# Two-layer block with forgetting attention, latent attention, gated convolutional FFNs and modulation

A Trainium2 kernel in raw Bass, and a series of changes to it. Each change is traced through the code, then its result is given.

SP streams weight chunks into two raw slots; ACT copies each into wh and DVE subtracts to get wl, and w_hi, w_lo and mm count these steps and the finished chunks. PE sums three partial products per k tile into one of two PJ banks, which ACT and DVE drain and count in ev_a and ev_d. The two attentions run in steps of scores, exponentials with a subtracted maximum, transposes and a weighted sum per pair of heads. In the last attention steps out_fill already issues the first products of the output projection for the pairs that o_lo counts as ready, up to the bound in EARLY, and dense issues the rest. Semaphores alone order the engines.

## The inputs

The reference program's inputs, by name, type and shape:

~~~text
x: float32 [1, 512, 1024]
c: float32 [1, 1024]
ada_w: float32 [2, 2, 1024, 3072]
ada_b: float32 [2, 2, 3072]
fox_w_in: float32 [1, 1024, 3088]
fox_b_f: float32 [1, 16]
fox_w_o: float32 [1, 1024, 1024]
mla_w_a: float32 [1, 1024, 672]
mla_g_q: float32 [1, 384]
mla_g_kv: float32 [1, 256]
mla_w_uq: float32 [1, 384, 1536]
mla_w_ukv: float32 [1, 256, 2048]
mla_w_o: float32 [1, 1024, 1024]
ffn_w_in: float32 [2, 1024, 5632]
ffn_conv_w: float32 [2, 3, 5632]
ffn_conv_b: float32 [2, 5632]
ffn_w_out: float32 [2, 2816, 1024]
final_g: float32 [1024]
~~~

## The kernel

This version passes the check below. Parts that the changes do not touch are left out, as marked.

~~~python
from contextlib import ExitStack
import numpy as np
import concourse.bass as bass
from concourse import mybir
F32 = mybir.dt.float32
F32R = mybir.dt.float32r
BF16 = mybir.dt.bfloat16
ALU = mybir.AluOpType
ACT = mybir.ActivationFunctionType
AX = mybir.AxisListType
P = 128
D = 1024
DT = D // P
S = 512
QB = S // P
HEADS = 16
HD = 64
PAIRS = HEADS // 2
ROPE = 32
MQ = HD + ROPE
QR, KVR = 384, 256
QRT, KVRT = QR // P, KVR // P
FF = 2816
FFT = FF // P
DOWN_K = (8, 7, 7)
SUBS = 4
MODT = 3 * DT
EPS = 1e-6
FOX_SCALE = float(HD) ** -0.5
MLA_SCALE = float(MQ) ** -0.5
MASKED = -1.0e30
C_FOX = 0
C_FOXO = C_FOX + 3 * PAIRS
C_UP0 = C_FOXO + DT
C_DOWN0 = C_UP0 + 2 * FFT
C_MA = C_DOWN0 + 3 * DT
C_KR = C_MA + QRT + KVRT
C_MLA = C_KR + 1
C_MLAO = C_MLA + 2 * HEADS
C_UP1 = C_MLAO + DT
C_DOWN1 = C_UP1 + 2 * FFT
C_END = C_DOWN1 + 3 * DT
C_UP, C_DOWN = (C_UP0, C_UP1), (C_DOWN0, C_DOWN1)
T_FOX = 0
T_FOXO = T_FOX + 3 * PAIRS
T_UP0 = T_FOXO + DT
T_DOWN0 = T_UP0 + 2 * FFT
T_MA = T_DOWN0 + DT
T_KR = T_MA + QRT + KVRT
T_MLA = T_KR + 1
T_MLAO = T_MLA + 2 * HEADS
T_UP1 = T_MLAO + DT
T_DOWN1 = T_UP1 + 2 * FFT
T_UP, T_DOWN = (T_UP0, T_UP1), (T_DOWN0, T_DOWN1)
U_FOX, U_MLA = 0, HEADS * QB
FOX_TR = 2 * QB + 1
MLA_TR = QB + 1
R_FOX = 0
R_MLA = R_FOX + FOX_TR * PAIRS
P_MLA = 8 * PAIRS
V_MLA = PAIRS
N_SUB = (0, 1, 2, 5)
N_CKV, N_CQ, N_FINAL = 3, 4, 6
SSQ_TILES = (DT, DT, DT, KVRT, QRT, DT, DT)
SSQ_END = [sum(t + 1 for t in SSQ_TILES[:n + 1]) for n in range(len(SSQ_TILES))]
SQ_END = [sum(SSQ_TILES[:n + 1]) for n in range(len(SSQ_TILES))]
AW = 2 * D
GW = D // QB
GT = GW // P
GK = AW // D
BLOCKS = 4
BW = D // BLOCKS
BT = BW // P
GATE0 = DT // GK
A_LOADS = DT + DT // GK
NORM1_ADA = DT
UP_ADA = A_LOADS
UP_TILES = A_LOADS + DT // 2
NORM2_ADA = UP_ADA + UP_TILES
NORM5_ADA = NORM2_ADA + DT // 2
AFTER_SCALE = {1: 2}
AFTER_GATE = {0: 1, 2: 2}
UP_FLAT = UP_TILES // 4
LAST_FILL = (0, 4, 8, 11, 14, 17, 19, 20, 21, 22, 24, 33)
MLA_FILL = (0, 3, 7, 11, 15, 19, 22, 33, 33)
FOX_ADA = {(0, 1): -4, (0, 2): -3, (0, 3): -2, (0, 4): -1,
           (1, 1): 0, (1, 3): 1, (1, 5): 2, (1, 7): 3, (2, 1): 4, (2, 3): 5, (2, 5): 6, (2, 7): 7}
FOX_ADA_LOAD = {(0, 0): -2, (0, 1): -1, (0, 2): 0, (0, 3): 1,
                (1, 0): 2, (1, 2): 3, (1, 3): 4, (1, 5): 5, (2, 0): 6, (2, 2): 7, (2, 3): 8, (2, 5): 9}
V_C = 0
V_B = V_C + DT
V_GF = V_B + SUBS * MODT
V_GQ = V_GF + DT
V_GKV = V_GQ + QRT
V_ROWS = V_GKV + KVRT
def chunk_k(n):
    if C_MLA <= n < C_MLAO:
        return QRT if (n - C_MLA) % 2 == 0 else KVRT
    for base in C_DOWN:
        if base <= n < base + 3 * DT:
            return DOWN_K[(n - base) % 3]
    return DT
def slot_loads(n):
    if n == C_KR or (C_MLA <= n < C_MLAO and (n - C_MLA) % 2 == 0):
        return 3
    return 1
def slot_count(n):
    return 16 * sum(slot_loads(c) for c in range(n % 2, n + 1, 2))
def build(nc, x, c, ada_w, ada_b, fox_w_in, fox_b_f, fox_w_o, mla_w_a, mla_g_q, mla_g_kv,
          mla_w_uq, mla_w_ukv, mla_w_o, ffn_w_in, ffn_conv_w, ffn_conv_b, ffn_w_out, final_g,
          rope, out):
    with ExitStack() as ctx:
        def sb(name, shape, dt):
            return ctx.enter_context(nc.sbuf_tensor(name, shape, dt))
        def sem(name):
            return ctx.enter_context(nc.semaphore(name))
        xT = sb("xT", [P, DT, S], F32)
        with nc.sbuf_tensor("first_ada", [P, DT * 2 * D], F32) as room:
            first_ada = room
        with nc.sbuf_tensor("below", [P, 2 * DT * S + FFT * S + DT * S], F32):
            with nc.sbuf_tensor("soft", [P, 10 * S], F32) as room:
# ... lines 122 to 132 left out
        rows = sb("rows", [P, S + GW], F32)
        sel = sb("sel", [P, PAIRS, P], F32R)
        cum = sb("cum", [P, S], F32R)
        rope_sb = sb("rope_sb", [P, S], F32)
        ident = sb("ident", [P, P], F32)
        ident_b = sb("ident_b", [P, P], BF16)
# ... lines 139 to 144 left out
        csil = sb("csil", [P, DT], F32)
        eps = sb("eps", [P, 1], F32)
        early = sb("early", [P, 8], F32)
        bf_sb = sb("bf_sb", [HEADS, 1], F32)
        pick = sb("pick", [P, 2], F32)
# ... lines 150 to 154 left out
        def bank(name):
            return ctx.enter_context(nc.psum_tensor(name, [P, S], F32))
        PJ = [bank(f"pj{i}") for i in range(2)]
        SC = [bank(f"sc{i}") for i in range(2)]
        TR = [bank(f"tr{i}") for i in range(2)]
        OV = [bank(f"ov{i}") for i in range(2)]
        def tile(g, t):
            return g[:, t * S:(t + 1) * S] if isinstance(t, int) else g[:, bass.ds(t * S, S)]
# ... lines 163 to 174 left out
        def v32_half(j):
            return v32.rearrange("p (k d) -> p k d", d=P)[:, :, j * HD:(j + 1) * HD]
        f_raw = soft[:, 0:DT * HEADS].rearrange("p (t n) -> p t n", n=HEADS)
        f_wh = gh[:, (FFT - 2) * S:(FFT - 2) * S + DT * HEADS].rearrange("p (t n) -> p t n", n=HEADS)
# ... lines 179 to 183 left out
        def tr_half(bk):
            return TR[bk][:, 0:QB * HD].rearrange("p (k d) -> p k d", d=HD)
        def tr_at(u):
            return u if u == 0 else u + 1
        def fox_tr_at(u):
            return u if u < 2 else u + 1
        def rows_of(h):
            return slice(h * HD, (h + 1) * HD)
        def halves(w):
            return (2 * w, 2 * w + 1)
# ... lines 194 to 202 left out
        F_PSUM = OV[0]
        hpre = [tmp[:, 2 + i, :] for i in range(2)]
        sqb = [tmp[:, i, :] for i in range(2)]
        def first(i):
            return isinstance(i, int) and i == 0
# ... lines 208 to 211 left out
        def took_v(r):
            return (r + 6) // FOX_TR
        def mla_p(x):
            return x + 1 - (x + 4) // MLA_TR
        def mla_v(x):
            return (x + 4) // MLA_TR
        raw_in = [sem(f"raw_in{i}") for i in range(2)]
        w_hi = sem("w_hi")
        w_lo = sem("w_lo")
        mm = sem("mm")
        ev_a = sem("ev_a")
        ev_d = sem("ev_d")
        vec_in = sem("vec_in")
        conv_in = sem("conv_in")
        rest_in = sem("rest_in")
        rope_in = sem("rope_in")
        consts = sem("consts")
        pc = sem("pc")
        cols_t = sem("cols_t")
        cols_r = sem("cols_r")
        x_in = [sem(f"x_in{i}") for i in range(QB)]
        x_t = sem("x_t")
        x_e = sem("x_e")
        ada_in = [sem(f"ada_in{i}") for i in range(2)]
        ada_used = sem("ada_used")
        ada0_in = [sem(f"ada0_in{i}") for i in range(BLOCKS)]
        f_in = sem("f_in")
        f_hi = sem("f_hi")
        f_lo = sem("f_lo")
        f_mm = sem("f_mm")
        pick_ok = sem("pick_ok")
# ... lines 243 to 312 left out
        def _(sp):
            vec = stage[:, 0, :]
            for src, r0, n in ((c.rearrange("b (t q) -> (b t) q", q=P), V_C, DT),
# ... lines 316 to 318 left out
                               (mla_g_kv.rearrange("l (t q) -> (l t) q", q=P), V_GKV, KVRT)):
                sp.dma_start(vec[r0:r0 + n, :], src).then_inc(vec_in, 16)
            for t in range(QB):
                sp.dma_start(xs[t], x[0, t * P:(t + 1) * P, :]).then_inc(x_in[t], 16)
            def slot_free(n):
                if not isinstance(n, int) or n >= 2:
                    sp.wait_ge(w_hi, n - 1)
                    sp.wait_ge(w_lo, n - 1)
            def ada_load(n):
                k, g = divmod(n, A_LOADS)
                w = ada_w[(k + 1) // 2, (k + 1) % 2]
                if n >= 2 - GATE0:
                    sp.wait_ge(ada_used, n + (GATE0 - 1))
                if g < DT:
                    to, src = ada_w_sb[:, n % 2, :], w[g * P:(g + 1) * P, 0:2 * D]
                else:
                    k0 = (g - DT) * GK * P
                    to = ada_w_sb[:, n % 2, :].rearrange("p (t n) -> p t n", n=D)
                    src = w[k0:k0 + GK * P, 2 * D:3 * D].rearrange("(t p) n -> p t n", p=P)
                sp.dma_start(to, src).then_inc(ada_in[n % 2], 16)
            def load(n0, kt, src, c0=0, c1=P):
                sp.dma_start(raw[:, n0 % 2, 0:kt, c0:c1], src.rearrange("(t p) n -> p t n", p=P)
                             ).then_inc(raw_in[n0 % 2], 16)
            fox = fox_w_in[0]
            for b in range(BLOCKS):
                for h in range(2):
                    k0 = h * (DT // 2)
                    for side in range(2):
                        c0 = side * D + b * BW
                        sp.dma_start(first_w[:, b, k0:k0 + DT // 2, side, :],
                                     ada_w[0, 0][k0 * P:(k0 + DT // 2) * P, c0:c0 + BW].rearrange(
                                         "(t p) n -> p t n", p=P)).then_inc(ada0_in[b], 16)
                if b == 1:
                    sp.dma_start(f_raw[:, :, :], fox[:, 3 * D:3 * D + HEADS].rearrange("(t p) n -> p t n", p=P)
                                 ).then_inc(f_in, 16)
                    load(C_FOX, DT, fox[:, 0:P])
            load(C_FOX + 1, DT, fox[:, D:D + P])
            sp.dma_start(bf_sb[:, :], fox_b_f.rearrange("l h -> h l")).then_inc(rest_in, 16)
            sp.wait_ge(x_t, 2 * QB)
            ada_load(-GATE0)
            slot_free(C_FOX + 2)
            load(C_FOX + 2, DT, fox[:, 2 * D:2 * D + P])
            for l in range(2):
                for j in range(3):
                    sp.dma_start(taps_in[0:2 * FFT, 4 * l + j, :],
                                 ffn_conv_w[l, j].rearrange("(t q) -> t q", q=P)).then_inc(conv_in, 16)
                sp.dma_start(taps_in[0:2 * FFT, 4 * l + 3, :],
                             ffn_conv_b[l].rearrange("(t q) -> t q", q=P)).then_inc(conv_in, 16)
            ada_load(1 - GATE0)
            sp.dma_start(rope_sb[HD:P, :], rope).then_inc(rope_in, 16)
            for j in range(3, 6):
                slot_free(C_FOX + j)
                load(C_FOX + j, DT, fox[:, (j % 3) * D + (j // 3) * P:(j % 3) * D + (j // 3 + 1) * P])
            for i in range((PAIRS - 2) // 2):
                for j in range(6):
                    n = C_FOX + 6 * i + 6 + j
                    c0 = (j % 3) * D + (2 * i + 2 + j // 3) * P
                    slot_free(n)
                    load(n, DT, fox[:, c0:c0 + P])
                    if (i, j) in FOX_ADA_LOAD:
                        ada_load(FOX_ADA_LOAD[i, j])
            def dense(base, src):
                with sp.Fori(0, DT // 2) as i:
                    for j in range(2):
                        slot_free(i * 2 + (base + j))
                        load(base + j, DT, src[:, bass.ds(i * (2 * P) + j * P, P)])
            def mlp(l):
                def up(i, j):
                    slot_free(i * 2 + (C_UP[l] + j))
                    load(C_UP[l] + j, DT, ffn_w_in[l][:, bass.ds(i * P + j * FF, P)])
                bubble = NORM5_ADA if l else NORM1_ADA
                for n in range(4):
                    up(n // 2, n % 2)
                    if n >= 2:
                        ada_load(bubble + n)
                flat = 4
                if l == 0:
                    for n in range(UP_ADA, UP_ADA + 2):
                        ada_load(n)
                    flat = 4 + UP_TILES
                    for n in range(4, flat):
                        up(n // 2, n % 2)
                        ada_load(UP_ADA + n - 2)
                with sp.Fori(flat // 2, FFT) as i:
                    for j in range(2):
                        up(i, j)
                with sp.Fori(0, DT // 2) as i:
                    for j in range(6):
                        k0 = sum(DOWN_K[:j % 3]) * P
                        kt = DOWN_K[j % 3]
                        slot_free(i * 6 + (C_DOWN[l] + j))
                        load(C_DOWN[l] + j, kt,
                             ffn_w_out[l][k0:k0 + kt * P, bass.ds(i * (2 * P) + (j // 3) * P, P)])
            for n in range(DT):
                slot_free(C_FOXO + n)
                load(C_FOXO + n, DT, fox_w_o[0][:, n * P:(n + 1) * P])
            mlp(0)
            r0 = QR + KVR
# ... lines 417 to 424 left out
            slot_free(C_KR)
            load(C_KR, DT, mla_w_a[0][:, r0 - HD:r0 + ROPE], 0, MQ)
            load(C_KR, DT, mla_w_a[0][:, r0 + ROPE // 2:r0 + ROPE], MQ, MQ + ROPE // 2)
            load(C_KR, DT, mla_w_a[0][:, r0:r0 + ROPE // 2], MQ + ROPE // 2, P)
            with sp.Fori(0, HEADS) as i:
                slot_free(i * 2 + C_MLA)
                uq = mla_w_uq[0]
                load(C_MLA, QRT, uq[:, bass.ds(i * MQ, MQ)], 0, MQ)
                load(C_MLA, QRT, uq[:, bass.ds(i * MQ + (HD + ROPE // 2), ROPE // 2)], MQ, MQ + ROPE // 2)
                load(C_MLA, QRT, uq[:, bass.ds(i * MQ + HD, ROPE // 2)], MQ + ROPE // 2, P)
                slot_free(i * 2 + (C_MLA + 1))
                load(C_MLA + 1, KVRT, mla_w_ukv[0][:, bass.ds(i * P, P)])
            dense(C_MLAO, mla_w_o[0])
            mlp(1)
            for f in range(2):
                for t in range(QB):
                    sp.wait_ge(fin_e, QB * f + t + 1)
                    sp.dma_start(out[0, t * P:(t + 1) * P, f * S:(f + 1) * S], xs[t][:, f * S:(f + 1) * S]
                                 ).then_inc(out_s, 16)
            sp.wait_ge(out_s, 16 * 2 * QB)
        @block.gpsimd
        def _(pool):
            pool.memset(ident[:, :], 0.0).then_inc(pc, 1)
            pool.memset(ones[:, :], 1.0).then_inc(consts, 1)
            for j, n in enumerate((D, QR, KVR)):
                pool.memset(inv_n[:, j:j + 1], 1.0 / n).then_inc(consts, 1)
            pool.memset(eps[:, :], EPS).then_inc(consts, 1)
            pool.wait_ge(pc, 1)
            pool.affine_select(out=ident[:, :], in_=ident[:, :], compare_op=ALU.not_equal, fill=1.0,
# ... lines 454 to 460 left out
            pool.affine_select(out=mask_b[:, :], in_=mask_b[:, :], compare_op=ALU.is_ge, fill=MASKED,
                               base=0, pattern=[[-1, P]], channel_multiplier=1).then_inc(pc, 1)
            for part, row0 in enumerate((0, 32, HD + 1, HD + 33)):
                pool.wait_ge(pc, 7 + part)
                pool.affine_select(out=sel[:, :, :], in_=flags, compare_op=ALU.not_equal, fill=1.0,
                                   base=-row0, pattern=[[-2, PAIRS], [0, P]], channel_multiplier=1
                                   ).then_inc(pc, 1)
            pool.wait_ge(kr, 2)
            for row0 in (HD, MQ):
                pool.tensor_copy(k32(1)[row0:row0 + ROPE, :], k32(0)[HD:MQ, :]).then_inc(kr_twin, 1)
        @block.scalar
        def _(act):
            def split(n0, i=0, per=0):
                kt = chunk_k(n0)
                n = i * per + n0
                act.wait_ge(raw_in[n0 % 2], landed(n0, i, per))
                if per or n0 >= 2:
                    act.wait_ge(mm, n - 1)
                act.activation(wh[:, n0 % 2, 0:kt, :], raw[:, n0 % 2, 0:kt, :], ACT.Copy).then_inc(w_hi, 1)
            def norm(n):
                act.activation(early[:, n:n + 1], eps[:, 0:1], ACT.Sqrt)
                act.wait_ge(mean, n + 1)
                act.activation(stat[:, 0, :], OV[0][:, 0:QB], ACT.Sqrt, bias=eps[:, 0:1]).then_inc(dev, 1)
            def modulated(k):
                act.wait_ge(mod_ok, k)
                for kt in range(DT):
                    high(k, kt)
# ... lines 488 to 534 left out
                act.activation(q_tile(gh, par), PJ[pbank(0, par)][:, :], ACT.Copy, scale=FOX_SCALE
                               ).then_inc(ev_a, 1)
            def fox_k(n, par):
                act.wait_ge(mm, n + 1)
                act.activation(k_tile(gh, par), PJ[pbank(1, par)][:, :], ACT.Copy).then_inc(ev_a, 1)
            def fox_v(n, par):
                act.wait_ge(mm, n + 1)
                act.activation(vT[:, 0:S // 2], PJ[pbank(2, par)][:, 0:S // 2], ACT.Copy).then_inc(ev_a, 1)
            act.wait_ge(mm, C_FOX + 1)
            split(C_FOX + 2)
            fox_q(C_FOX, 0)
            act.wait_ge(fg_a, 1)
            act.activation(fga[3], fga[2], ACT.Exp, scale=-1.0).then_inc(fg_a, 1)
            act.wait_ge(fg_a, 2)
            act.activation(fga[4], fga[3], ACT.Ln, bias=ones[0:HEADS, 0:1]).then_inc(fg_a, 1)
            act.activation(early[:, 7:8], eps[:, 0:1], ACT.Exp)
            act.wait_ge(mm, C_FOX + 2)
            split(C_FOX + 3)
            fox_k(C_FOX + 1, 0)
            for j in range(2):
                act.wait_ge(fg_d, 6 + j)
                act.activation(cum[HD + 32 * j:HD + 32 * j + HEADS, :],
                               cum[32 * j:32 * j + HEADS, :].bitcast(F32), ACT.Copy).then_inc(cum_ok, 1)
            act.wait_ge(cols_t, 2)
            act.activation(conv[:, :, :, :], TR[1][:, 0:16 * FFT], ACT.Copy).then_inc(cols_r, 1)
            def mod_rows(k):
                act.wait_ge(ada_used, A_LOADS * (k - 1) + (DT + GATE0))
                act.activation(row_w, (OV[1] if k == 1 else SC[0])[:, :], ACT.Copy).then_inc(row_sb, 1)
            def gate_rows(k):
                act.wait_ge(ada_used, A_LOADS * k + GATE0)
                act.activation(row_g, (SC[1] if k else OV[1])[:, 0:GW], ACT.Copy).then_inc(gate_sb, 1)
            def exp(u, unit, b):
                nc_ = (b + 1) * P
                act.wait_ge(nmax_s, unit + 1)
                act.activation(prob[u % 4][:, 0:nc_], SC[u % 2][:, 0:nc_], ACT.Exp,
                               bias=nmax[:, u % 8:u % 8 + 1], accum_out=rsum[:, u % 8:u % 8 + 1]
                               ).then_inc(expd, 1)
# ... lines 572 to 578 left out
            def fox_step(i, w, fill, nxt):
                j, d = divmod(w, 4)
                R = i * (2 * FOX_TR) + R_FOX
# ... lines 582 to 605 left out
            for w in range(8):
                fox_step(0, w, True, None)
                if w == 5:
                    gate_rows(0)
            last = PAIRS // 2 - 1
            with act.Fori(1, last) as i:
                for w in range(8):
# ... lines 613 to 627 left out
            def dense(C, T, norm_n):
                def step(i, j, nxt):
                    if nxt is not None and j == 1:
                        residual(i * 2 + j, i * 2 + (T + j), norm_n, j)
                    split_after(C + j, i, 2, nxt)
                    if nxt is None or j == 0:
                        residual(i * 2 + j, i * 2 + (T + j), norm_n, j)
                with act.Fori(0, DT // 2 - 1) as i:
                    for j in range(2):
                        step(i, j, None)
                for j in range(2):
                    step(DT // 2 - 1, j, DT - 2)
            def mlp(l, norm_n):
                C, T = C_UP[l], T_UP[l]
# ... lines 642 to 651 left out
                if l == 0:
                    act.activation(early[:, 7:8], eps[:, 0:1], ACT.Silu)
                    for i in range(UP_FLAT):
                        for par in range(2):
# ... lines 656 to 666 left out
                C, T = C_DOWN[l], T_DOWN[l]
# ... lines 668 to 701 left out
            act.wait_ge(kr, 2)
            act.activation(k32(0)[MQ:P, :], k32(0)[HD:MQ, :], ACT.Copy).then_inc(ev_a, 1)
            split(C_KR + 2)
            def mla_nope(n_q, par):
# ... lines 706 to 708 left out
            def mla_take_v(n_kv):
                act.wait_ge(mm, n_kv + 1)
                act.activation(vT[0:HD, :], PJ[(T_MLA + 1) % 2][HD:P, :], ACT.Copy).then_inc(ev_a, 1)
            split_after(C_MLA, 0, 0, 0)
            mla_nope(C_MLA, 0)
            split_after(C_MLA + 1, 0, 0, 0)
            mla_take_v(C_MLA + 1)
            def mla_step(t, s, fill, nxt):
                j, b = s // QB, s % QB
                R = t * (2 * MLA_TR) + R_MLA
                n0 = C_MLA + 2 * (j + 1)
                v = turned_unit(t, s)
                if v is not None and v < 8:
                    r = MLA_TR * (v // QB) + tr_at(v % QB)
                    turned(v // QB % 2, v % QB, R + r, (R_MLA + r) % 2)
                if s < 8:
                    exp(s, t * 8 + (U_MLA + s), b)
                if b == 3 and s != 7 and not (first(t) and s == 3):
                    pair_take(t + (s // QB // 2 - 1), PAIRS)
                if fill and b == 1:
                    mla_nope(t * 4 + n0, 1 - j)
                if fill and b == 2:
                    split_after(n0, t, 4, nxt)
                if fill and b == 3:
                    act.wait_ge(tr_r, R + (MLA_TR * j + 2))
                    mla_take_v(t * 4 + (n0 + 1))
                    split_after(n0 + 1, t, 4, nxt)
# ... lines 736 to 754 left out
        def _(dve):
            def f32(ap):
                return ap.bitcast(F32)
            def split(n0, i=0, per=0):
                kt = chunk_k(n0)
                dve.wait_ge(w_hi, i * per + (n0 + 1))
                dve.tensor_tensor(wl[:, n0 % 2, 0:kt, :], raw[:, n0 % 2, 0:kt, :],
                                  f32(wh[:, n0 % 2, 0:kt, :]), ALU.subtract).then_inc(w_lo, 1)
# ... lines 763 to 834 left out
            dve.wait_ge(consts, 6)
            dve.tensor_tensor(pick[:, :], ident[:, 0:P:HD], ident[:, HD // 2:P:HD], ALU.add).then_inc(pick_ok, 1)
            block_shift_scale(0)
            dve.wait_ge(f_hi, 1)
# ... lines 839 to 843 left out
            dve.wait_ge(f_mm, 1)
            dve.wait_ge(rest_in, 16)
            dve.tensor_scalar(fga[0], F_PSUM[0:HEADS, :], bf_sb[:, 0:1], None, ALU.add).then_inc(fg_d, 1)
            dve.wait_ge(fg_d, 2)
# ... lines 848 to 853 left out
            def fox_k(n_tile, par):
                dve.wait_ge(ev_a, n_tile + 1)
                dve.tensor_tensor(k_tile(gl, par), PJ[pbank(1, par)][:, :], f32(k_tile(gh, par)), ALU.subtract
                                  ).then_inc(ev_d, 1)
# ... lines 858 to 890 left out
            def fox_step(i, w, fill, nxt):
                j, d = divmod(w, 4)
                R = i * (2 * FOX_TR) + R_FOX
# ... lines 894 to 914 left out
            for w in range(8):
                fox_step(0, w, True, None)
            last = PAIRS // 2 - 1
            with dve.Fori(1, last) as i:
                for w in range(8):
# ... lines 920 to 932 left out
            def dense(C, T, k, norm_n):
                def step(i, j, nxt):
                    if nxt is None or j == 0:
                        split_after(C + j, i, 2, nxt)
                    dve.wait_ge(mm, i * 2 + (C + j + 1))
                    residual(i * 2 + j, j, i * 2 + (T + j), (T + j) % 2, k, norm_n)
                    if nxt is not None and j == 1:
                        split_after(C + j, i, 2, nxt)
                dve.memset(ssq[:, :], 0.0).then_inc(ssq_s, 1)
                with dve.Fori(0, DT // 2 - 1) as i:
                    for j in range(2):
                        step(i, j, None)
                for j in range(2):
                    step(DT // 2 - 1, j, DT - 2)
            def mlp(l, k, norm_n):
                C, T = C_UP[l], T_UP[l]
# ... lines 949 to 981 left out
                C, T = C_DOWN[l], T_DOWN[l]
# ... lines 983 to 994 left out
                            split_after(C + j, i, 6, nxt)
                dve.memset(ssq[:, :], 0.0).then_inc(ssq_s, 1)
                with dve.Fori(0, DT // 2 - 1) as i:
                    down(i, None)
                down(DT // 2 - 1, 6 * (DT // 2 - 1))
            gate(0)
            dve.wait_ge(gate_ok, 1)
            dense(C_FOXO, T_FOXO, 0, 1)
            shift_scale(1)
            norm(1)
            modulated(1, 1)
            mlp(0, 1, 2)
            norm(2)
            modulated(2, 2)
            s0 = SSQ_END[N_CKV - 1]
            dve.wait_ge(rope_in, 16)
            dve.memset(ssq[:, :], 0.0).then_inc(ssq_s, 1)
            def latents_pre(n, norm_n, gcol):
                first_ = QRT if n == KVRT else 0
                dve.wait_ge(rb, norm_n + 1)
                for j in range(n):
                    dve.scalar_tensor_tensor(out=tmp[:, first_ + j, :], in0=tmp[:, first_ + j, :],
                                             scalar=cols[:, gcol + j:gcol + j + 1], in1=OV[1][:, :],
                                             op0=ALU.mult, op1=ALU.mult).then_inc(cn_pre, 1)
            def latents_lo(n, done):
                first_ = QRT if n == KVRT else 0
                for j in range(n):
                    to, hi = (ckv_tile(gl, j), ckv_tile(gh, j)) if n == KVRT else (hl[:, j, :], hh[:, j, :])
                    dve.wait_ge(cn_hi, done + j + 1)
                    dve.tensor_tensor(to, tmp[:, first_ + j, :], f32(hi), ALU.subtract).then_inc(cn_lo, 1)
            for j in range(QRT + KVRT):
# ... lines 1026 to 1044 left out
            dve.wait_ge(ssq_s, SSQ_END[N_CQ])
            dve.tensor_tensor(kt[0:ROPE, :], bk[HD:MQ, :], rope_sb[HD:MQ, :], ALU.mult).then_inc(kr, 1)
            dve.tensor_tensor(rope_sb[0:ROPE, :], bk[MQ:P, :], rope_sb[MQ:P, :], ALU.mult).then_inc(ev_d, 1)
            dve.wait_ge(ev_d, T_KR + 1)
            latents_pre(QRT, N_CQ, V_GQ)
            dve.wait_ge(kr, 1)
            dve.tensor_tensor(k32(0)[HD:MQ, :], kt[0:ROPE, :], rope_sb[0:ROPE, :], ALU.add).then_inc(kr, 1)
            latents_lo(QRT, KVRT)
            split(C_KR + 2)
            def mla_rotate(n_q, par):
                dve.wait_ge(mm, n_q + 1)
                dve.scalar_tensor_tensor(out=q32(par)[HD:P, :], in0=PJ[T_MLA % 2][HD:P, :], scalar=MLA_SCALE,
                                         in1=rope_sb[HD:P, :], op0=ALU.mult, op1=ALU.mult).then_inc(ev_d, 1)
            def mla_take_k(n_kv, par):
                dve.wait_ge(mm, n_kv + 1)
                dve.tensor_copy(k32(par)[0:HD, :], PJ[(T_MLA + 1) % 2][0:HD, :]).then_inc(ev_d, 1)
            shift_scale(3)
            split_after(C_MLA, 0, 0, 0)
# ... lines 1063 to 1065 left out
            def mla_step(t, s, fill, nxt):
                j, b = s // QB, s % QB
                R = t * (2 * MLA_TR) + R_MLA
                n0 = C_MLA + 2 * (j + 1)
                if s < 8:
                    maximum(s, t * 8 + (U_MLA + s), b)
                if s <= 8 and (s or not first(t)):
                    normalise(s - 1, t * 8 + (U_MLA + s - 1), (s - 1) % QB)
                if s < 8 and b == 3:
                    dve.wait_ge(tr_r, R + (MLA_TR * j + 2))
                    dve.tensor_copy(v32_half(j), tr_half((R_MLA + MLA_TR * j + 1) % 2)).then_inc(v_out, 1)
                if b == 3 and s != 7 and not (first(t) and s == 3):
                    pair_take(t + (s // QB // 2 - 1), PAIRS)
                if fill and b == 1:
                    mla_rotate(t * 4 + n0, 1 - j)
                if fill and b == 2:
                    mla_take_k(t * 4 + (n0 + 1), 1 - j)
                    split_after(n0, t, 4, nxt)
                if fill and b == 3:
                    split_after(n0 + 1, t, 4, nxt)
# ... lines 1086 to 1093 left out
            dve.wait_ge(gate_ok, 3)
            dense(C_MLAO, T_MLAO, 2, 5)
            norm(5)
            modulated(3, 5)
# ... lines 1098 to 1105 left out
        def _(pe):
# ... lines 1107 to 1119 left out
            def bank_free(tile_n):
                if not isinstance(tile_n, int) or tile_n >= 2:
                    pe.wait_ge(ev_a, tile_n - 1)
                    pe.wait_ge(ev_d, tile_n - 1)
# ... lines 1124 to 1138 left out
            def norm(n, col):
                pe.wait_ge(ssq_s, SSQ_END[n])
                for b in range(QB):
                    ins = pe.matmul(OV[0][:, b:b + 1], ssq[:, b * P:(b + 1) * P], inv_n[:, col:col + 1],
                                    start=True, stop=True)
                ins.then_inc(mean, 1)
            def norm_over(n, col, first_part):
                ada_part(first_part)
                norm(n, col)
                ada_part(first_part + 1)
                spread(n)
                for part in range(first_part + 2, first_part + DT // 2):
                    ada_part(part)
# ... lines 1152 to 1228 left out
            def q_product(kt):
                product(C_FOX, 0, 0, 3 * kt, 3 * kt + 3, h_h, h_l, PJ[T_FOX % 2])
            def taps():
                pe.wait_ge(conv_in, 16 * 8)
                for j in range(8):
                    ins = pe.transpose(TR[1][:, j * 2 * FFT:(j + 1) * 2 * FFT],
                                       taps_in[0:2 * FFT, j, :], ident[0:2 * FFT, 0:2 * FFT])
                ins.then_inc(cols_t, 1)
# ... lines 1237 to 1253 left out
            for kt in range(DT // 2):
                q_product(kt)
            block_rows(3)
            for kt in range(DT // 2, DT):
                pe.wait_ge(h_lo, kt + 1)
                f_product(kt)
                if kt == DT // 2 + 1:
                    turn_block(3)
                    q_product(kt - 1)
                    q_product(kt)
            for kt in range(DT - 2, DT):
                q_product(kt)
            for j in range(1, 3):
                bank_free(T_FOX + j)
                product(C_FOX + j, 0, 0, 0, 3 * DT, h_h, h_l, PJ[(T_FOX + j) % 2])
            taps()
            pe.wait_ge(cum_ok, 2)
            pe.wait_ge(pc, 11)
            def scores(u, unit, par, b):
                nc_ = (b + 1) * P
                sc = SC[u % 2][:, 0:nc_]
                pe_wait_used(unit)
                q = slice(b * P, (b + 1) * P)
                pe.matmul(sc, q32(par)[:, q], k32(par)[:, 0:nc_], start=True, stop=False)
                pe.matmul(SC[u % 2][:, b * P:nc_], ident_b[:, :], mask_b[:, :], start=False, stop=True
                          ).then_inc(score, 1)
            def pair_scores(unit, pair, par, b):
                nc_ = (b + 1) * P
                q = slice(b * P, nc_)
                pe_wait_used(unit)
                pe_wait_used(unit + 1)
# ... lines 1285 to 1309 left out
            def fox_free(r):
                if r >= 2:
                    if (r - 2) % FOX_TR == 2:
                        pe.wait_ge(v_out, took_v(r - 1))
                    else:
                        pe.wait_ge(p_out, took_p(r - 1))
            def pair_weighted(t, each, done_p=0, done_v=0):
                pe.wait_ge(p_out, t * 8 + (done_p + 8))
                pe.wait_ge(v_out, t * each + (done_v + each))
                for kb in range(QB):
                    for h in range(2):
                        o = pt_off(h, kb, kb)
                        ins = pe.matmul(OV[0][rows_of(h), kb * P:S],
                                        v32_half(h)[:, kb, :],
                                        soft[:, o:o + S - kb * P], start=kb == 0, stop=kb == QB - 1)
                        if kb == QB - 1:
                            ins.then_inc(pv, 1)
            EARLY = {C_FOXO: 3 * (DT - 1) + 12, C_MLAO: 3 * (DT - 1) + 12}
            def g_h(kt):
                return tile(gh, kt)
            def g_l(kt):
                return tile(gl, kt)
            def out_fill(C, T, done, each, lo, hi):
                for n in range(lo, min(hi, EARLY[C])):
                    j, at = divmod(n, 3 * (DT - 1))
                    if at == 0:
                        bank_free(T + j)
                    if at % 3 == 0:
                        pe.wait_ge(o_lo, done + each * (at // 3 + 1))
                    product(C + j, 0, 0, at, at + 1, g_h, g_l, PJ[(T + j) % 2])
            def fox_fill(i, j, a, e):
                n0 = C_FOX + 3 * (j + 1)
                for w in range(3):
# ... lines 1343 to 1348 left out
            def fox_step(i, w, fill, early):
                j, d = divmod(w, 4)
                R = i * (2 * FOX_TR) + R_FOX
# ... lines 1352 to 1356 left out
                if fill:
                    fox_fill(i, j, 18 * d, 18 * d + 9)
                if early is not None:
                    out_fill(C_FOXO, T_FOXO, 0, 1, LAST_FILL[early], LAST_FILL[early + 1])
                if w or not first(i):
                    for v in halves(w - 1):
                        fox_free(R + fox_turn(v))
                        turn(v, i * 16 + (U_FOX + v), R + fox_turn(v), fox_turn(v) % 2, v % 2, v % 8 // 2)
                if fill:
                    fox_fill(i, j, 18 * d + 9, 18 * d + 18)
                if (i, w) in FOX_ADA:
                    ada_part(FOX_ADA[i, w])
                if early is not None:
                    out_fill(C_FOXO, T_FOXO, 0, 1, LAST_FILL[early + 1], LAST_FILL[early + 2])
                if d == 0 and (w or not first(i)):
                    pair_weighted(i * 2 + j - 1, 1)
                if w == 8:
                    out_fill(C_FOXO, T_FOXO, 0, 1, LAST_FILL[10], LAST_FILL[11])
                if w < 8 and d == 1:
                    pe.wait_ge(ev_d, t0)
                    fox_free(R + (FOX_TR * j + 2))
                    for q in range(QB):
                        ins = pe.transpose(TR[FOX_TR * j % 2][:, q * P:(q + 1) * P],
                                           vT[:, q * P:(q + 1) * P], ident[:, :])
                    ins.then_inc(tr_r, 1)
            last = PAIRS // 2 - 1
            for i in range(last):
                for w in range(8):
                    fox_step(i, w, True, None)
            for w in range(9):
                fox_step(last, w, w < 4, 2 * (w - 4) if w >= 4 else None)
            def dense(C, T, heads_done):
                pe.wait_ge(o_lo, heads_done)
                for j, a in enumerate((3 * (DT - 1), EARLY[C] - 3 * (DT - 1))):
                    product(C + j, 0, 0, a, 3 * DT, g_h, g_l, PJ[(T + j) % 2])
                with pe.Fori(1, DT // 2) as i:
                    for j in range(2):
                        bank_free(i * 2 + (T + j))
                        product(C + j, i, 2, 0, 3 * DT, g_h, g_l, PJ[(T + j) % 2])
            def mlp(l):
                def up(i, js):
                    for j in js:
                        bank_free(i * 4 + (T_UP[l] + j))
                        product(C_UP[l] + j, i, 4, 0, 3 * DT, h_h, h_l, PJ[(T_UP[l] + j) % 2])
                two_tiles(C_UP[l], T_UP[l], DT * (2 * l + 1))
                if l == 0:
                    for n in range(2):
                        ada_part(UP_ADA + n)
                    for i in range(UP_FLAT):
                        for j in range(0 if i else 2, 4):
                            up(i, (j,))
                            ada_part(UP_ADA + 4 * i + j)
                            if j == 0 and i - 1 in AFTER_SCALE:
                                turn_scale(AFTER_SCALE[i - 1])
                            if j == 0 and i - 1 in AFTER_GATE:
                                turn_gate(AFTER_GATE[i - 1])
                else:
                    up(0, (2, 3))
                    turn_gate(3)
                with pe.Fori(UP_FLAT if l == 0 else 1, FFT // 2) as i:
                    up(i, range(4))
                with pe.Fori(0, DT // 2) as i:
                    for j in range(6):
                        k0 = sum(DOWN_K[:j % 3])
                        if j % 3 == 0:
                            bank_free(i * 2 + (T_DOWN[l] + j // 3))
                        pe.wait_ge(g_lo, FFT * l + k0 + DOWN_K[j % 3])
                        product(C_DOWN[l] + j, i, 6, 0, 3 * DOWN_K[j % 3], lambda kt: tile(gh, k0 + kt),
                                lambda kt: tile(gl, k0 + kt), PJ[(T_DOWN[l] + j // 3) % 2],
                                start=j % 3 == 0, stop=j % 3 == 2)
            turn_gate(0)
            dense(C_FOXO, T_FOXO, PAIRS)
            turn_scale(1)
            norm_over(1, 0, NORM1_ADA)
# ... lines 1431 to 1461 left out
            def mla_step(t, s, fill):
                j, b = s // QB, s % QB
                R = t * (2 * MLA_TR) + R_MLA
                n0 = C_MLA + 2 * (j + 1)
                t0 = t * 4 + (T_MLA + 2 * (j + 1))
                if fill:
                    for w, (a, e, rh, rl) in enumerate(((0, 9, uq_h, uq_l), (9, 15, ukv_h, ukv_l))):
                        lo, hi = max(6 * b, a), min(6 * b + 6, e)
                        if lo >= hi:
                            continue
                        if lo == a:
                            bank_free(t0 + w)
                        product(n0 + w, t, 4, lo - a, hi - a, rh, rl, PJ[(T_MLA + w) % 2])
                if s < 8:
                    if b == 0:
                        pe.wait_ge(ev_d, t0)
                    scores(s, t * 8 + (U_MLA + s), j, b)
                if b == 2 and s != 6 and not (first(t) and s == 2):
                    pair_weighted(t + (s // QB // 2 - 1), 2, P_MLA, V_MLA)
                v = turned_unit(t, s)
                if v is not None and v < 8:
                    x = MLA_TR * (v // QB) + tr_at(v % QB)
                    mla_free(t, x + (1 if b == 2 else 0))
                    turn(v, t * 8 + (U_MLA + v), R + x, (R_MLA + x) % 2, v // QB % 2, v % QB)
                if s < 8 and b == 2:
                    for q in range(QB):
                        ins = pe.transpose(TR[(R_MLA + MLA_TR * j + 1) % 2][:, q * HD:(q + 1) * HD],
                                           vT[0:HD, q * P:(q + 1) * P], ident[0:HD, 0:HD])
                    ins.then_inc(tr_r, 1)
            for s in range(8):
                mla_step(0, s, True)
            last = HEADS // 2 - 1
            with pe.Fori(1, last) as t:
                for s in range(8):
                    mla_step(t, s, True)
            for s in range(12):
                mla_step(last, s, s < QB)
                if s >= QB:
                    out_fill(C_MLAO, T_MLAO, PAIRS, 1, MLA_FILL[s - QB], MLA_FILL[s - QB + 1])
            dense(C_MLAO, T_MLAO, 2 * PAIRS)
            norm_over(5, 0, NORM5_ADA)
            mlp(1)
            norm(6, 0)
            spread(6)
            for f in range(2):
                pe.wait_ge(fin, 4 * (f + 1))
                for t in range(QB):
                    if 4 * f + t >= 2:
                        pe.wait_ge(fin_e, 4 * f + t - 1)
                    for q in range(4):
                        ins = pe.transpose(SC[t % 2][:, q * P:(q + 1) * P], xT[:, 4 * f + q, t * P:(t + 1) * P],
                                           ident[:, :])
                    ins.then_inc(fin_t, 1)
_INS = ['x', 'c', 'ada_w', 'ada_b', 'fox_w_in', 'fox_b_f', 'fox_w_o', 'mla_w_a', 'mla_g_q', 'mla_g_kv',
# ... lines 1516 to 1521 left out
def kernel(**inputs):
# ... lines 1523 to 1526 left out
    for name in _INS + ['rope']:
        a = rope_table() if name == 'rope' else np.ascontiguousarray(inputs[name])
        arrays[f"in_{name}_dram"] = a
        args.append(nc.dram_tensor(f"in_{name}_dram", a.shape, mybir.dt.from_np(a.dtype),
                                   kind="ExternalInput").ap())
    args.append(nc.dram_tensor("out_0_dram", (1, S, D), F32, kind="ExternalOutput").ap())
# ... lines 1533 to 1536 left out
~~~

## The check

Each version is built for the chip and then run in the instruction-level simulator with its race detector on. The run must end, and the outputs must be finite and agree with the reference within bounds. A version can fail by a data race (a PSUM bank conflict among them), a semaphore race, a deadlock, NaN or inf, wrong values, a read of memory that it has not written, or a refusal by the build. The simulator fills memory that was never written with NaN and refuses most reads of bytes that still belong to an earlier tile.

## Change 1, to the kernel above

~~~diff
--- before.py
+++ after.py
@@ -81,8 +81,7 @@
 AFTER_SCALE = {1: 2}
 AFTER_GATE = {0: 1, 2: 2}
 UP_FLAT = UP_TILES // 4
-LAST_FILL = (0, 4, 8, 11, 14, 17, 19, 20, 21, 22, 24, 33)
-MLA_FILL = (0, 3, 7, 11, 15, 19, 22, 33, 33)
+LAST_FILL = (0, 4, 8, 11, 14, 17, 20, 22, 24, 26, 28, 42)
 FOX_ADA = {(0, 1): -4, (0, 2): -3, (0, 3): -2, (0, 4): -1,
            (1, 1): 0, (1, 3): 1, (1, 5): 2, (1, 7): 3, (2, 1): 4, (2, 3): 5, (2, 5): 6, (2, 7): 7}
 FOX_ADA_LOAD = {(0, 0): -2, (0, 1): -1, (0, 2): 0, (0, 3): 1,
@@ -224,7 +223,6 @@
         vec_in = sem("vec_in")
         conv_in = sem("conv_in")
         rest_in = sem("rest_in")
-        rope_in = sem("rope_in")
         consts = sem("consts")
         pc = sem("pc")
         cols_t = sem("cols_t")
@@ -365,7 +363,7 @@
                 sp.dma_start(taps_in[0:2 * FFT, 4 * l + 3, :],
                              ffn_conv_b[l].rearrange("(t q) -> t q", q=P)).then_inc(conv_in, 16)
             ada_load(1 - GATE0)
-            sp.dma_start(rope_sb[HD:P, :], rope).then_inc(rope_in, 16)
+            sp.dma_start(rope_sb[HD:P, :], rope).then_inc(rest_in, 16)
             for j in range(3, 6):
                 slot_free(C_FOX + j)
                 load(C_FOX + j, DT, fox[:, (j % 3) * D + (j // 3) * P:(j % 3) * D + (j // 3 + 1) * P])
@@ -547,7 +545,6 @@
             act.activation(fga[3], fga[2], ACT.Exp, scale=-1.0).then_inc(fg_a, 1)
             act.wait_ge(fg_a, 2)
             act.activation(fga[4], fga[3], ACT.Ln, bias=ones[0:HEADS, 0:1]).then_inc(fg_a, 1)
-            act.activation(early[:, 7:8], eps[:, 0:1], ACT.Exp)
             act.wait_ge(mm, C_FOX + 2)
             split(C_FOX + 3)
             fox_k(C_FOX + 1, 0)
@@ -1007,7 +1004,7 @@
             norm(2)
             modulated(2, 2)
             s0 = SSQ_END[N_CKV - 1]
-            dve.wait_ge(rope_in, 16)
+            dve.wait_ge(rest_in, 32)
             dve.memset(ssq[:, :], 0.0).then_inc(ssq_s, 1)
             def latents_pre(n, norm_n, gcol):
                 first_ = QRT if n == KVRT else 0
@@ -1324,7 +1321,7 @@
                                         soft[:, o:o + S - kb * P], start=kb == 0, stop=kb == QB - 1)
                         if kb == QB - 1:
                             ins.then_inc(pv, 1)
-            EARLY = {C_FOXO: 3 * (DT - 1) + 12, C_MLAO: 3 * (DT - 1) + 12}
+            EARLY = {C_FOXO: 6 * (DT - 1), C_MLAO: 3 * (DT - 1) + 12}
             def g_h(kt):
                 return tile(gh, kt)
             def g_l(kt):
@@ -1495,9 +1492,9 @@
                 for s in range(8):
                     mla_step(t, s, True)
             for s in range(12):
+                if s >= QB:
+                    out_fill(C_MLAO, T_MLAO, PAIRS, 1, 5 * (s - QB), 5 * (s - QB + 1))
                 mla_step(last, s, s < QB)
-                if s >= QB:
-                    out_fill(C_MLAO, T_MLAO, PAIRS, 1, MLA_FILL[s - QB], MLA_FILL[s - QB + 1])
             dense(C_MLAO, T_MLAO, 2 * PAIRS)
             norm_over(5, 0, NORM5_ADA)
             mlp(1)
~~~

The change drops MLA_FILL and the early Exp call, enlarges LAST_FILL and the C_FOXO entry of EARLY, moves the MLA out_fill before mla_step, and signals the rope load on rest_in. Two things are to be checked: whether rest_in reaching 16 can only mean that the bf_sb load has landed, and whether out_fill and dense together issue every partial product of C_FOXO + 1 exactly once.

The bf_sb load ends in `.then_inc(rest_in, 16)`, and now the load into `rope_sb[HD:P, :]` ends in the same increment. DVE makes `dve.wait_ge(rest_in, 16)` and then reads `bf_sb[:, 0:1]` in the add into fga[0]. Between the two loads SP waits for x_t at 8 and, in `slot_free(C_FOX + 2)`, for w_hi and w_lo at 1. `ada_load(-GATE0)` and `ada_load(1 - GATE0)` wait for nothing, since -4 and -3 lie under `2 - GATE0`.

SP does not wait on rest_in between them, so both loads can be in flight. The Trainium skill's DMA page states that completion is not FIFO per issuing engine and that two transfers on one semaphore can fill each other's count. The rope load can therefore bring rest_in to 16 before bf_sb has landed. The later wait for 32 covers both loads; the wait for 16 names neither.

The products are complete: the fills chain from 0 to 42, and dense resumes C_FOXO + 1 at 42 - 21 = 21. The semaphore race on rest_in remains.

Verdict: it fails with a semaphore race.

Result: the version failed with a semaphore race.

~~~text
SemaphoreRace: DVE (I-2384) waits for semaphore $109 rest_in >= 16, which can be met by SP (I-80) (incremented it to 16) and also by SP (I-95) (incremented it to 32): on hardware the wait may pass after either.
~~~

## Change 2, to the kernel above

~~~diff
--- before.py
+++ after.py
@@ -81,8 +81,7 @@
 AFTER_SCALE = {1: 2}
 AFTER_GATE = {0: 1, 2: 2}
 UP_FLAT = UP_TILES // 4
-LAST_FILL = (0, 4, 8, 11, 14, 17, 19, 20, 21, 22, 24, 33)
-MLA_FILL = (0, 3, 7, 11, 15, 19, 22, 33, 33)
+LAST_FILL = (0, 4, 8, 11, 14, 17, 20, 22, 24, 26, 28, 42)
 FOX_ADA = {(0, 1): -4, (0, 2): -3, (0, 3): -2, (0, 4): -1,
            (1, 1): 0, (1, 3): 1, (1, 5): 2, (1, 7): 3, (2, 1): 4, (2, 3): 5, (2, 5): 6, (2, 7): 7}
 FOX_ADA_LOAD = {(0, 0): -2, (0, 1): -1, (0, 2): 0, (0, 3): 1,
@@ -547,7 +546,6 @@
             act.activation(fga[3], fga[2], ACT.Exp, scale=-1.0).then_inc(fg_a, 1)
             act.wait_ge(fg_a, 2)
             act.activation(fga[4], fga[3], ACT.Ln, bias=ones[0:HEADS, 0:1]).then_inc(fg_a, 1)
-            act.activation(early[:, 7:8], eps[:, 0:1], ACT.Exp)
             act.wait_ge(mm, C_FOX + 2)
             split(C_FOX + 3)
             fox_k(C_FOX + 1, 0)
@@ -1495,9 +1493,9 @@
                 for s in range(8):
                     mla_step(t, s, True)
             for s in range(12):
+                if s >= QB:
+                    out_fill(C_MLAO, T_MLAO, PAIRS, 1, 5 * (s - QB), 5 * (s - QB + 1))
                 mla_step(last, s, s < QB)
-                if s >= QB:
-                    out_fill(C_MLAO, T_MLAO, PAIRS, 1, MLA_FILL[s - QB], MLA_FILL[s - QB + 1])
             dense(C_MLAO, T_MLAO, 2 * PAIRS)
             norm_over(5, 0, NORM5_ADA)
             mlp(1)
~~~

The change gives LAST_FILL larger entries ending at 42, replaces MLA_FILL with steps of five products issued before mla_step, and removes the early Exp call. Two things are to be checked: whether the clamp by EARLY in out_fill makes the fills stop exactly where dense resumes, and whether each o_lo and bank_free wait of the moved MLA fill is met by work that PE has already issued.

out_fill runs `range(lo, min(hi, EARLY[C]))`, and 3 * (DT - 1) is 21, so n counts 21 products of chunk C and then those of C + 1. From w = 4 to 8 the ten LAST_FILL calls chain 0 to 28, and the `w == 8` line takes 28 to min(42, 33) = 33. dense resumes chunk C at 21 and C + 1 at 33 - 21 = 12. The MLA ranges run to 40, are cut at 33 and meet the same 12.

The MLA fills wait for o_lo at 8 + at // 3 + 1, at most 15, for n = 18 before step 7. That is seven pairs, and pair 6 went through pair_weighted in step 2 of `last`. bank_free(T_MLAO) before step 4 and bank_free(T_MLAO + 1) before step 8 need the last head's two tiles drained. Their 15 products go six to a step and end in step 2, where PE also issues the vT transposes that mla_take_v awaits on tr_r.

The larger LAST_FILL entries move bank_free(T_FOXO + 1), at n = 21, from w = 8 to w = 7. It asks for pair 7's v tile, whose products PE issued by w = 3 and whose vT it transposed at w = 5.

The dropped Exp wrote only early and raised no semaphore.

Verdict: it passes the check.

Result: the version passed the check.

## Change 3, on top of change 2

~~~diff
--- before.py
+++ after.py
@@ -546,6 +546,7 @@
             act.activation(fga[3], fga[2], ACT.Exp, scale=-1.0).then_inc(fg_a, 1)
             act.wait_ge(fg_a, 2)
             act.activation(fga[4], fga[3], ACT.Ln, bias=ones[0:HEADS, 0:1]).then_inc(fg_a, 1)
+            act.activation(early[:, 7:8], eps[:, 0:1], ACT.Exp)
             act.wait_ge(mm, C_FOX + 2)
             split(C_FOX + 3)
             fox_k(C_FOX + 1, 0)
@@ -1322,7 +1323,7 @@
                                         soft[:, o:o + S - kb * P], start=kb == 0, stop=kb == QB - 1)
                         if kb == QB - 1:
                             ins.then_inc(pv, 1)
-            EARLY = {C_FOXO: 3 * (DT - 1) + 12, C_MLAO: 3 * (DT - 1) + 12}
+            EARLY = {C_FOXO: 6 * (DT - 1), C_MLAO: 3 * (DT - 1) + 12}
             def g_h(kt):
                 return tile(gh, kt)
             def g_l(kt):
~~~

The change restores the early Exp call and raises the C_FOXO entry of EARLY from 33 to 42. Two things are to be checked: whether the LAST_FILL ranges reach the product at which dense resumes C_FOXO + 1, and whether the o_lo counts that out_fill waits for up to the new bound are reached without work PE issues later.

LAST_FILL holds (0, 4, 8, 11, 14, 17, 20, 22, 24, 26, 28, 42). The steps w = 4 to 8 of `last` take consecutive pairs of entries from 0 to 28, and the `w == 8` line takes 28 to 42, where `min(hi, EARLY[C])` is now 42 as well. Here n = 21 to 41 are products 0 to 20 of C_FOXO + 1. dense starts that chunk at 42 - 21 = 21 and runs to 24, so all 24 products are issued once. Chunk C_FOXO still gets 0 to 20 from the fills and 21 to 23 from dense.

The new products n = 33 to 41 wait for o_lo at 5, 6 and 7. PE has already waited for 7 in step w = 6, at n = 18, and pair 6 went through pair_weighted at w = 4, since i * 2 + j - 1 is 6 there. o_lo at 8, for pair 7, is asked for only by dense, after pair_weighted at w = 8.

The restored Exp writes early[:, 7:8] and increments nothing.

Verdict: it passes the check.

Result: the version passed the check.

## Change 4, on top of change 3

~~~diff
--- before.py
+++ after.py
@@ -81,7 +81,8 @@
 AFTER_SCALE = {1: 2}
 AFTER_GATE = {0: 1, 2: 2}
 UP_FLAT = UP_TILES // 4
-LAST_FILL = (0, 4, 8, 11, 14, 17, 20, 22, 24, 26, 28, 42)
+LAST_FILL = (0, 4, 8, 11, 14, 17, 19, 20, 21, 22, 24, 33)
+MLA_FILL = (0, 3, 7, 11, 15, 19, 22, 33, 33)
 FOX_ADA = {(0, 1): -4, (0, 2): -3, (0, 3): -2, (0, 4): -1,
            (1, 1): 0, (1, 3): 1, (1, 5): 2, (1, 7): 3, (2, 1): 4, (2, 3): 5, (2, 5): 6, (2, 7): 7}
 FOX_ADA_LOAD = {(0, 0): -2, (0, 1): -1, (0, 2): 0, (0, 3): 1,
@@ -546,7 +547,6 @@
             act.activation(fga[3], fga[2], ACT.Exp, scale=-1.0).then_inc(fg_a, 1)
             act.wait_ge(fg_a, 2)
             act.activation(fga[4], fga[3], ACT.Ln, bias=ones[0:HEADS, 0:1]).then_inc(fg_a, 1)
-            act.activation(early[:, 7:8], eps[:, 0:1], ACT.Exp)
             act.wait_ge(mm, C_FOX + 2)
             split(C_FOX + 3)
             fox_k(C_FOX + 1, 0)
~~~

The change puts back the earlier LAST_FILL ending at 33, defines MLA_FILL without using it in the printed code, and removes the early Exp call, leaving EARLY as it was. Two things are to be checked: whether later Exp activations are independent of the removed write to early, and whether the last LAST_FILL entry meets the product at which dense resumes C_FOXO + 1.

The removed activation wrote early[:, 7:8] and had no then_inc. exp reads SC and nmax, writes prob and rsum, waits for nmax_s and raises expd; early is none of its operands. The Trainium skill's ScalarE page says that a pass of the compiler back end puts a table load before every activation that needs one, so the later exponentials use the right set without that call.

LAST_FILL now ends in 21, 22, 24, 33. At w = 8 the fills run 21 to 22 and 22 to 24, and the `w == 8` line runs 24 to min(33, 42) = 33. EARLY still holds 42 for C_FOXO, so dense begins C_FOXO + 1 at 42 - 21 = 21. The values n = 33 to 41, which are products 12 to 20, are issued by neither.

q_product shows that k tile kt owns products 3 * kt to 3 * kt + 2, so k tiles 4, 5 and 6 are missing altogether. The PJ bank for output columns 128 to 255 sums 15 of its 24 products, and the residual receives wrong values.

Verdict: it gives wrong values.

Result: the version gave wrong values.

~~~text
output 0 (1, 512, 1024): relative error 3.724e-01 (under 2e-2 is asked for); farthest at (0, 114, 373): -8.156723976135254 for 7.178091526031494
~~~

## Change 5, to the kernel above

~~~diff
--- before.py
+++ after.py
@@ -1495,9 +1495,9 @@
                 for s in range(8):
                     mla_step(t, s, True)
             for s in range(12):
+                if s >= QB:
+                    out_fill(C_MLAO, T_MLAO, PAIRS, 1, 5 * (s - QB), 5 * (s - QB + 1))
                 mla_step(last, s, s < QB)
-                if s >= QB:
-                    out_fill(C_MLAO, T_MLAO, PAIRS, 1, MLA_FILL[s - QB], MLA_FILL[s - QB + 1])
             dense(C_MLAO, T_MLAO, 2 * PAIRS)
             norm_over(5, 0, NORM5_ADA)
             mlp(1)
~~~

The change issues the MLA out_fill before mla_step rather than after it, in steps of five products instead of the MLA_FILL ranges. Two things are to be checked: whether the ranges of five, clamped by EARLY, end exactly where dense resumes C_MLAO + 1, and whether the o_lo and bank_free waits now placed ahead of mla_step depend only on work PE has already issued.

For s = 4 to 11 the ranges are 0 to 5, 5 to 10 and so on up to 35 to 40. out_fill cuts each at EARLY[C_MLAO] = 33, so s = 10 issues 30 to 32 and s = 11 issues nothing. n = 0 to 20 are products 0 to 20 of C_MLAO, and n = 21 to 32 are products 0 to 11 of C_MLAO + 1. dense resumes them at 21 and at 33 - 21 = 12, so each chunk gets its 24 products once.

The o_lo waits are 8 + at // 3 + 1. Before steps 4, 5, 6 and 7 they reach 10, 12, 13 and 15; for C_MLAO + 1 they start over at 9. The count 15 covers pairs 0 to 6, and pair 6 went through pair_weighted in step 2 of `last`.

bank_free(T_MLAO) before step 4 and bank_free(T_MLAO + 1) before step 8 ask for the last head's two tiles. PE issues their 15 products in steps 0 to 2, and in step 2 also the vT transposes that mla_take_v awaits on tr_r.

Verdict: it passes the check.

Result: the version passed the check.

## Change 6, on top of change 5

~~~diff
--- before.py
+++ after.py
@@ -1370,8 +1370,6 @@
                     out_fill(C_FOXO, T_FOXO, 0, 1, LAST_FILL[early + 1], LAST_FILL[early + 2])
                 if d == 0 and (w or not first(i)):
                     pair_weighted(i * 2 + j - 1, 1)
-                if w == 8:
-                    out_fill(C_FOXO, T_FOXO, 0, 1, LAST_FILL[10], LAST_FILL[11])
                 if w < 8 and d == 1:
                     pe.wait_ge(ev_d, t0)
                     fox_free(R + (FOX_TR * j + 2))
~~~

The change removes the out_fill that PE issued from LAST_FILL[10] to LAST_FILL[11] after pair_weighted in the step with w == 8. Two things are to be checked: whether the remaining fills and dense together issue every product of C_FOXO + 1 into its PJ bank, and whether every wait on o_lo needed before dense reads gh and gl is still made.

In the step w = 8 early is 8, so the two remaining fills run LAST_FILL[8] = 21 to 22 and 22 to LAST_FILL[10] = 24. The removed line was the one that ran 24 to 33. With 3 * (DT - 1) = 21, the fills now issue products 0 to 20 of C_FOXO and only 0 to 2 of C_FOXO + 1. dense still computes its start from EARLY: 33 - 21 = 12 for the second chunk, and it runs to 24.

Products 3 to 11 of C_FOXO + 1 are issued nowhere. By q_product's ranges, 3 * kt to 3 * kt + 3, these are all three products of k tiles 1, 2 and 3. PJ[(T_FOXO + 1) % 2] holds a sum of 15 products instead of 24.

The waits are in order. The removed fill asked o_lo for 2, 3 and 4, and dense asks for PAIRS = 8 before it reads gh and gl; `bank_free(T + j)` at n = 21 is still made. So the run proceeds, and output columns 128 to 255 of the projection carry wrong values into the residual.

Verdict: it gives wrong values.

Result: the version gave wrong values.

~~~text
output 0 (1, 512, 1024): relative error 4.124e-01 (under 2e-2 is asked for); farthest at (0, 312, 18): -4.517218589782715 for 11.030609130859375
~~~
